# A change to a kernel

A Trainium2 kernel in Tile for eight cores. Each change is traced through the code before it is run; then its result is given, and at the end why.

## The inputs

From the reference program:

~~~python
D_MODEL = 2048
BATCH = 1
SEQ = 512
DEPTH = 1
MEM_LEN = 256
HEAD_DIM = 128
N_CONV_GROUPS = 4
CONV_W = N_CONV_GROUPS * HEAD_DIM
CONV_K = 31
N_FOX_HEADS = 8
FOX_W = N_FOX_HEADS * HEAD_DIM
N_MEM_HEADS = 4
MEM_W = N_MEM_HEADS * HEAD_DIM
MIX_W = CONV_W + FOX_W + MEM_W
Q_BLOCK = 128
EPS = 1e-6
FORGET_BIAS_INIT = 2.0
SPLITS = (
    CONV_W,
    2 * CONV_W,
    3 * CONV_W,
    3 * CONV_W + FOX_W,
    3 * CONV_W + 2 * FOX_W,
    3 * CONV_W + 3 * FOX_W,
    3 * CONV_W + 3 * FOX_W + N_FOX_HEADS,
    3 * CONV_W + 4 * FOX_W + N_FOX_HEADS,
    3 * CONV_W + 4 * FOX_W + N_FOX_HEADS + MEM_W,
)
D_IN = 3 * CONV_W + 4 * FOX_W + N_FOX_HEADS + 2 * MEM_W
kernel_name = "hybrid_conformer_fox_memory_layer"
_drawn_inputs = setup_float32
def setup_float32(seed: int = 0) -> dict:
    key = jax.random.key(0)
    ks = jax.random.split(key, 16)
    n = jax.random.normal
    f32 = jnp.float32
    return {
        "x": n(ks[0], (BATCH, SEQ, D_MODEL), f32),
        "mem": n(ks[1], (BATCH, MEM_LEN, D_MODEL), f32),
        "norm_g": 1.0 + 0.05 * n(ks[2], (DEPTH, D_MODEL), f32),
        "mem_norm_g": 1.0 + 0.05 * n(ks[3], (DEPTH, D_MODEL), f32),
        "w_in": n(ks[4], (DEPTH, D_MODEL, D_IN), f32) * D_MODEL ** -0.5,
        "b_f": FORGET_BIAS_INIT + 0.1 * n(ks[5], (DEPTH, N_FOX_HEADS), f32),
        "conv_w": n(ks[6], (DEPTH, CONV_K, CONV_W), f32) * CONV_K ** -0.5,
        "conv_b": 0.02 * n(ks[7], (DEPTH, CONV_W), f32),
        "conv_ln_g": 1.0 + 0.05 * n(ks[8], (DEPTH, CONV_W), f32),
        "conv_ln_b": 0.02 * n(ks[9], (DEPTH, CONV_W), f32),
        "w_conv_pw": n(ks[10], (DEPTH, CONV_W, CONV_W), f32) * CONV_W ** -0.5,
        "w_mem_kv": n(ks[11], (DEPTH, D_MODEL, 2 * MEM_W), f32) * D_MODEL ** -0.5,
        "w_out": n(ks[12], (DEPTH, MIX_W, D_MODEL), f32) * MIX_W ** -0.5,
        "final_g": 1.0 + 0.05 * n(ks[13], (D_MODEL,), f32),
    }
def setup_float32(seed=0):
    import zlib
    import numpy as np
    out = dict(_drawn_inputs(seed))
    spreads = {}
    factors = {'norm_g': 2.746,
     'mem_norm_g': 8.0,
     'b_f': 52.72,
     'conv_b': 7.977,
     'conv_ln_g': 5.575,
     'conv_ln_b': 36.416}
    for name, (base, spread) in spreads.items():
        noise = np.random.default_rng([zlib.crc32(name.encode()), seed]).standard_normal(out[name].shape)
        drawn = base * np.exp(spread * noise) if base else spread * noise
        out[name] = __import__('jax').numpy.asarray(drawn.astype(out[name].dtype))
    for name, factor in factors.items():
        out[name] = (out[name] * factor).astype(out[name].dtype)
    return out
def setup_inputs():
    return {k: jnp.asarray(v).astype(jnp.bfloat16) for k, v in setup_float32(0).items()}
~~~

## The kernel

This version passes the check below.

~~~python
from concourse import mybir
import concourse.bass as bass
from concourse.libnrt import PhysicalAddress, get_dma_mask_from_physical, logical_to_physical_core_id
BF = mybir.dt.bfloat16
F32 = mybir.dt.float32
I32 = mybir.dt.int32
ALU = mybir.AluOpType
ACTF = mybir.ActivationFunctionType
AX = mybir.AxisListType
ET = mybir.EngineType
EPS = 1e-6
AXES = ("core_a", "core_b", "hbm")
GROUPS = [list(range(8))]
D = 2048
FAR = 1e30
QSCALE = 128.0 ** -0.5
def input_shard_spec():
    return {
        "x": (None, None, AXES),
        "mem": (None, None, AXES),
        "norm_g": (None, AXES),
        "mem_norm_g": (None, AXES),
        "conv_w": (None, None, AXES),
        "conv_b": (None, AXES),
        "w_mem_kv": (None, None, AXES),
        "w_out": (None, None, AXES),
        "final_g": (AXES,),
    }
def kernel(tc, ins, outs):
    nc = tc.nc
    out = outs[0]
    V, A, P, T, SP = nc.vector, nc.scalar, nc.gpsimd, nc.tensor, nc.sync
    SYNC = mybir.DependencyInfo(mybir.DependencyClass.Sync, mybir.DependencyReason.DATA)
    with (
        tc.sbuf_pool(name="sb", bufs=1) as sb,
        tc.sbuf_pool(name="wk", bufs=2) as wk,
        tc.psum_pool(name="pp", bufs=2) as pp,
        tc.psum_pool(name="pm", bufs=4) as pm,
        tc.psum_pool(name="pz", bufs=1) as pz,
        tc.manual_schedule(engines={ET.PE, ET.DVE, ET.Activation, ET.Pool}),
    ):
        def st(shape, dt, name):
            return sb.tile(shape, dt, name=name, tag=name)
        def pmt(shape, dt, name):
            return pm.tile(shape, dt, name=name, tag="pm")
        xT = [st([128, 8, 512], BF, f"xT{i}") for i in range(2)]
        s_all = st([128, 8, 4], F32, "s_all")
        s_mem = st([128, 8, 2], F32, "s_mem")
        memT = [st([128, 8, 256], BF, f"memT{i}") for i in range(2)]
        u_all = st([128, 4, 64], BF, "u_all")
        cg_all = st([128, 4, 64], BF, "cg_all")
        f_all = st([128, 8, 2], BF, "f_all")
        kv_all = st([128, 8, 256], BF, "kv_all")
        mq_all = st([128, 8, 64], BF, "mq_all")
        yf_all = [st([128, 8, 128], BF, f"yf_all{i}") for i in range(4)]
        yc_all = st([128, 4, 8, 64], BF, "yc_all")
        ym_all = st([128, 4, 8, 64], BF, "ym_all")
        z_all = [st([128, 8, 256], BF, f"z_all{b}") for b in range(4)]
        zq = [st([128, 8, 4], BF, f"zq{b}") for b in range(4)]
        shared = [*xT, *xT, s_all, f_all, s_mem, *memT, u_all, cg_all, kv_all, mq_all, *yf_all, yc_all, ym_all, *z_all, *zq]
        xr = st([128, 4, 256], BF, "xr")
        gg = st([128, 4], BF, "gg")
        for i in range(2):
            SP.dma_start(out=xr[:, 2 * i:2 * i + 2, :], in_=ins["x"][0, i * 256:(i + 1) * 256, :].rearrange("(b p) c -> p b c", p=128))
            if i == 0:
                SP.dma_start(out=gg[:, 0:2], in_=ins["norm_g"][0, :].rearrange("(k p) -> p k", p=128))
        mr = st([128, 2, 256], BF, "mr")
        pida = A.partition_id()
        pid = SP.partition_id()
        w_in = ins["w_in"]
        late, late2, late3, late4 = [], [], [], []
        def wslice(dst, col, n):
            return SP.dma_start(out=dst, in_=w_in[0, :, bass.ds(col, n)].rearrange("(j p) c -> p j c", p=128))
        def whalf(eng, dst, col, n, kk):
            return eng.dma_start(out=dst[:, kk::2, :], in_=w_in[0, :, bass.ds(col, n)].rearrange("(r k p) c -> k p r c", k=2, p=128)[kk])
        def wt(n, name):
            return st([128, 16, n], BF, name)
        w_ab, w_q, w_k, w_v = wt(128, "w_ab"), wt(128, "w_q"), wt(128, "w_k"), wt(130, "w_v")
        w_cg, w_kv, w_mq, w_fg = wt(64, "w_cg"), wt(128, "w_kv"), wt(128, "w_mq"), wt(128, "w_fg")
        w_o = wt(256, "w_o")
        w_pw = st([128, 4, 512], BF, "w_pw")
        cw = st([128, 64], BF, "cw")
        gf = st([128, 256], BF, "gf")
        bf_t = st([128, 1], BF, "bf_t")
        cb_t = st([64, 1], BF, "cb_t")
        lng = st([128, 8], BF, "lng")
        V.memset(cw[:], 0.0)
        fc = st([128, 2, 8], BF, "fc")
        whalf(A, w_ab[:, :, 0:64], pida * 64, 64, 0)
        whalf(A, w_ab[:, :, 64:128], pida * 64 + 512, 64, 0)
        first = [whalf(SP, w_q[:], pid * 128 + 1536, 128, 0)]
        first.append(SP.dma_start(out=fc[:], in_=w_in[0, bass.ds(pid * 256, 256), 4608:4616].rearrange("(k p) c -> p k c", p=128)))
        second = [whalf(SP, w_k[:], pid * 128 + 2560, 128, 0),
                  whalf(SP, w_v[:, :, 0:128], pid * 128 + 3584, 128, 0)]
        third = [whalf(SP, w_ab[:, :, 0:64], pid * 64, 64, 1),
                 whalf(SP, w_ab[:, :, 64:128], pid * 64 + 512, 64, 1),
                 SP.dma_start(out=cw[0:31, :], in_=ins["conv_w"][0, :, :]),
                 whalf(SP, w_q[:], pid * 128 + 1536, 128, 1)]
        late.append(whalf(SP, w_k[:], pid * 128 + 2560, 128, 1))
        late.append(SP.dma_start(out=gg[:, 2:4], in_=ins["mem_norm_g"][0, :].rearrange("(k p) -> p k", p=128)))
        late.append(SP.dma_start(out=mr[:], in_=ins["mem"][0, :, :].rearrange("(b p) c -> p b c", p=128)))
        late.append(whalf(SP, w_v[:, :, 0:128], pid * 128 + 3584, 128, 1))
        late.append(SP.dma_start(out=cb_t[:], in_=ins["conv_b"][0, :].rearrange("(c o) -> c o", o=1)))
        late.append(wslice(w_cg[:], pid * 64 + 1024, 64))
        late.append(SP.dma_start(out=bf_t[:], in_=ins["b_f"][0:1, bass.ds(pid, 1)].to_broadcast([128, 1])))
        late.append(SP.dma_start(out=lng[:, 0:4], in_=ins["conv_ln_g"][0, :].rearrange("(p c) -> p c", c=4)))
        late.append(SP.dma_start(out=lng[:, 4:8], in_=ins["conv_ln_b"][0, :].rearrange("(p c) -> p c", c=4)))
        for kk, group in enumerate((late, late2)):
            group.append(SP.dma_start(out=w_kv[:, kk::2, :], in_=ins["w_mem_kv"][0, :, :].rearrange("(r k p) c -> k p r c", k=2, p=128)[kk]))
        late2.append(whalf(SP, w_mq[:], pid * 128 + 5640, 128, 0))
        late2.append(whalf(SP, w_mq[:], pid * 128 + 5640, 128, 1))
        late2.append(wslice(w_fg[:], pid * 128 + 4616, 128))
        late3.append(SP.dma_start(out=w_pw[:], in_=ins["w_conv_pw"][0, :, :].rearrange("(p c) o -> p c o", c=4)))
        late4.append(SP.dma_start(out=w_o[:, 0:4, :], in_=ins["w_out"][0, 0:512, :].rearrange("(p r) c -> p r c", r=4)))
        for i, n in ((4, 4), (8, 8)):
            late4.append(SP.dma_start(out=w_o[:, i:i + n, :], in_=ins["w_out"][0, i * 128:(i + n) * 128, :].rearrange("(j p) c -> p j c", p=128)))
        late4.append(SP.dma_start(out=gf[:], in_=ins["final_g"][:].rearrange("(o c) -> o c", o=1).to_broadcast([128, 256])))
        def after(group, ev, why):
            for i in group:
                tc.add_manual_dep(i.ins, ev.ins.name, SYNC, reason=why)
        ident = st([128, 128], BF, "ident")
        P.memset(ident[:], 0.0)
        P.affine_select(out=ident[:], in_=ident[:], pattern=[[-1, 128]], compare_op=ALU.not_equal,
                        fill=1.0, base=0, channel_multiplier=1)
        cmask = st([128, 128], BF, "cmask")
        P.memset(cmask[:], 0.0)
        P.affine_select(out=cmask[:], in_=cmask[:], pattern=[[-1, 128]], compare_op=ALU.is_ge,
                        fill=FAR, base=0, channel_multiplier=1)
        onesf = st([128, 128], F32, "onesf")
        V.memset(onesf[:], 1.0)
        ones_m = st([128, 128], BF, "ones_m")
        V.memset(ones_m[:], 1.0)
        U4 = [st([128, 544], BF, f"U4{g}") for g in range(2)]
        V.memset(U4[0][:], 0.0)
        warm = st([128, 1], F32, "warm")
        A.activation(warm[:], onesf[:, 0:1], ACTF.Sqrt)
        gT = st([128, 4], F32, "gT")
        V.tensor_copy(gT[:, 0:2], gg[:, 0:2])
        with tc.collective(replica_groups=GROUPS, shared_outs=[t[:] for t in shared], sems=len(shared) - 5) as cc:
            sems = list(cc.sems)
            def together(*sends):
                sem = sems.pop(0)
                inc = sum(cc.remote_dma_broadcast_einops(dst, src, remote_sem=sem, **kw) for dst, src, kw in sends)
                cc.wait_inc(sem, inc, acquire=[dst for dst, _, _ in sends])
            def bcast(dst, src, **kw):
                together((dst, src, kw))
            ALL = dict(repeat="R p f -> S p R f")
            BLK = dict(repeat="R p c f -> S p c R f")
            ROWS = dict(rearrange="R (a b) (S f) -> S (R a) b f", sizes={"a": 16, "b": 4, "f": 64})
            ssq = st([128, 6], F32, "ssq")
            sqj = st([128, 256], BF, "sqj")
            xg = [st([128, 512], BF, f"xg{kk}") for kk in range(2)]
            ps_t = {(kk, h): pmt([128, 2, 128], BF, f"ps_t{kk}{h}") for kk in range(2) for h in range(2)}
            xev = []
            def xput(kk, h):
                xev.append(V.tensor_scalar(xg[kk][:, h * 256:(h + 1) * 256], ps_t[kk, h][:].rearrange("p b f -> p (b f)"),
                                gT[:, kk:kk + 1], None, ALU.mult))
                more = [(s_all[:].bitcast(I32), ssq[:, 0:4].bitcast(I32), ALL)] if (kk, h) == (0, 1) else []
                together(*more, (xT[kk][:, :, h * 256:(h + 1) * 256], xg[kk][:, h * 256:(h + 1) * 256], ALL))
            def xtr(kk, h):
                for b in (2 * h, 2 * h + 1):
                    T.transpose(ps_t[kk, h][:, b - 2 * h, :], xr[:, b, kk * 128:(kk + 1) * 128], ident[:])
            ps_wm = pz.tile([128, 512], F32, name="ps_wm", tag="pz1")
            def pe_warm(n):
                for i in range(n):
                    T.matmul(ps_wm[:], lhsT=ones_m[:], rhs=U4[0][:, 0:512], start=True, stop=True)
            pe_warm(3)
            xtr(0, 0)
            xtr(0, 1)
            pe_warm(7)
            for b in range(2):
                A.activation(sqj[:], xr[:, b, :], ACTF.Square, accum_out=ssq[:, b:b + 1])
            xput(0, 0)
            after(first, xev[-1], "x goes first")
            sqk = st([128, 256], BF, "sqk")
            for b in range(2, 4):
                V.tensor_tensor_reduce(out=sqk[:], in0=xr[:, b, :], in1=xr[:, b, :], scale=1.0, scalar=0.0,
                                       op0=ALU.mult, op1=ALU.add, accum_out=ssq[:, b:b + 1])
            V.memset(U4[1][:], 0.0)
            xput(0, 1)
            after(second, xev[-1], "x goes first")
            ones32 = st([1, 512], F32, "ones32")
            V.memset(ones32[:], 1.0)
            id32 = st([128, 128], F32, "id32")
            V.tensor_copy(id32[:], ident[:])
            e4 = st([128, 32], BF, "e4")
            for t in range(4):
                V.tensor_copy(e4[32 * t:32 * t + 32, :], ident[32 * t:32 * t + 32, 32 * t:32 * t + 32])
            def mm(ps, w, src, lo, hi):
                for i in range(lo, hi):
                    kk, r = i // 8, i % 8
                    T.matmul(ps, lhsT=w[:, 2 * r + kk, :], rhs=src[kk][:, r, :], start=(i == 0), stop=(i == 15))
            def proj(w, name, lo=0, hi=16, ps=None):
                if ps is None:
                    ps = pp.tile([128, 512], F32, name=name, tag="pp")
                mm(ps[:], w, xT, lo, hi)
                return ps
            ps_ab = [pz.tile([128, 256], F32, name=f"ps_ab{h}", tag=f"pz{h}") for h in range(2)]
            def abmm(kk, h):
                for r in range(8):
                    T.matmul(ps_ab[h][:], lhsT=w_ab[:, 2 * r + kk, :], rhs=xT[kk][:, r, h * 256:(h + 1) * 256],
                             start=(kk == 0 and r == 0), stop=(kk == 1 and r == 7))
            ps_q = [pp.tile([128, 256], F32, name=f"ps_q{h}", tag="pp") for h in range(2)]
            def qmm(kk, h):
                for r in range(8):
                    T.matmul(ps_q[h][:], lhsT=w_q[:, 2 * r + kk, :], rhs=xT[kk][:, r, h * 256:(h + 1) * 256],
                             start=(kk == 0 and r == 0), stop=(kk == 1 and r == 7))
            ps_v = [pmt([128, 2, 129], F32, f"ps_v{hb}") for hb in range(2)]
            ps_R = pmt([128, 512], F32, "ps_R")
            ps_k = pmt([128, 512], F32, "ps_k")
            def vproj(b, kk):
                for r in range(8):
                    T.matmul(ps_v[b // 2][:, b % 2, :], lhsT=xT[kk][:, r, b * 128:(b + 1) * 128],
                             rhs=w_v[:, 2 * r + kk, 0:129], start=False, stop=(kk == 1 and b % 2 == 1 and r == 7))
            abmm(0, 0)
            xtr(1, 0)
            xtr(1, 1)
            for ps in ps_v:
                T.matmul(ps[:].rearrange("p b f -> p (b f)"), lhsT=ones_m[:], rhs=U4[0][:, 0:258], start=True, stop=False)
            qmm(0, 0)
            abmm(0, 1)
            qmm(0, 1)
            fs = st([128, 8, 2], BF, "fs")
            A.activation(fs[:], fc[:].rearrange("p k c -> p c k"), ACTF.Copy)
            bcast(f_all[:].rearrange("p r k -> p (r k)").bitcast(I32).rearrange("p (r f) -> p r f", r=8), fs[:].rearrange("p c k -> p (c k)").bitcast(I32),
                  rearrange="R p (S f) -> S p R f", sizes={"f": 1})
            A.activation(w_v[:, :, 128], f_all[:].rearrange("p r k -> p (r k)"), ACTF.Copy)
            xput(1, 0)
            after(third, xev[-1], "x goes first")
            rc = st([128, 4], F32, "rc")
            V.reduce_sum(rc[:, 0:4], s_all[:].rearrange("p r f -> p f r"), axis=AX.X)
            V.tensor_scalar(rc[:, 0:4], rc[:, 0:4], 1.0 / D, EPS, ALU.mult, ALU.add)
            A.activation(rc[:, 0:4], rc[:, 0:4], ACTF.Sqrt)
            A.activation(warm[:], onesf[:, 0:1], ACTF.Tanh)
            V.reciprocal(rc[:, 0:4], rc[:, 0:4])
            dg = st([128, 2, 4, 128], BF, "dg")
            rcb = st([128, 4], BF, "rcb")
            rcl = st([128, 4], F32, "rcl")
            V.tensor_copy(rcb[:], rc[:])
            V.tensor_tensor(out=rcl[:], in0=rc[:], in1=rcb[:], op=ALU.subtract)
            for i, part in enumerate((rcb, rcl)):
                V.tensor_tensor(out=dg[:, i], in0=ident[:].unsqueeze(1).to_broadcast([128, 4, 128]),
                                in1=part[:].unsqueeze(2).to_broadcast([128, 4, 128]), op=ALU.mult)
            rch = st([128, 4], F32, "rch")
            V.tensor_scalar(rch[:], rc[:], 0.5, None, ALU.mult)
            xput(1, 1)
            after(late, xev[-1], "x goes first")
            for b in range(4):
                P.memset(z_all[b][:, 1:8, :].bitcast(I32), 0)
                P.memset(zq[b][:, 1:8, :].bitcast(I32), 0)
            cbc = st([128, 512], F32, "cbc")
            P.partition_broadcast(cbc[:, 0:8], onesf[0:1, 0:8])
            proj(w_k, "ps_k", 0, 8, ps_k)
            pidt = T.partition_id()
            below = "a core index is below 8, so its quarter is 0 or 1"
            half, flip = [nc.s_assert_within(v >> 2, 0, 1, skip_runtime_bounds_check_because=below) for v in (pidt, 7 - pidt)]
            for b in range(4):
                vproj(b, 0)
            for i in range(2):
                T.matmul(ps_R[:], lhsT=ones_m[:], rhs=dg[:, i].rearrange("p b f -> p (b f)"), start=(i == 0), stop=(i == 1))
            R = st([128, 512], F32, "R")
            A.activation(R[:], ps_R[:], ACTF.Copy)
            idkv = st([128, 384], BF, "idkv")
            V.tensor_copy(idkv[:, 0:128], ident[:])
            cw4 = st([128, 2, 4, 32], BF, "cw4")
            V.tensor_copy(cw4[:], cw[:].rearrange("k (g c) -> k g c", g=2).unsqueeze(2).to_broadcast([128, 2, 4, 32]))
            abmm(1, 0)
            qmm(1, 0)
            abmm(1, 1)
            ps_cw = pz.tile([128, 2, 32], F32, name="ps_cw", tag="pz0")
            for g in range(2):
                T.matmul(ps_cw[:, g, :], lhsT=cw4[:, g, :, :].rearrange("k t c -> k (t c)"), rhs=ident[:, 0:32], start=True, stop=True)
            qmm(1, 1)
            ab = wk.tile([128, 512], F32, name="ab", tag="g")
            th = wk.tile([64, 512], F32, name="th", tag="t")
            u = st([64, 512], BF, "u")
            def gate_a(h):
                sl = slice(h * 256, (h + 1) * 256)
                V.tensor_tensor(out=ab[64:128, sl], in0=ps_ab[h][64:128, :], in1=R[64:128, sl], op=ALU.mult)
                A.activation(th[:, sl], ab[64:128, sl], ACTF.Tanh, scale=0.5)
                V.tensor_tensor(out=ab[0:64, sl], in0=ps_ab[h][0:64, :], in1=R[0:64, sl], op=ALU.mult)
            def gate_b(h):
                sl = slice(h * 256, (h + 1) * 256)
                V.scalar_tensor_tensor(out=u[:, sl], in0=th[:, sl], scalar=1.0, in1=ab[0:64, sl], op0=ALU.add, op1=ALU.mult)
                for g in range(2):
                    for t in range(4):
                        dst, src = U4[g][32 * t:32 * t + 32, h * 256 + 30 - t:h * 256 + 286 - t], u[32 * g:32 * g + 32, sl]
                        if 4 * g + t < 5:
                            V.tensor_copy(dst, src)
                        else:
                            A.activation(dst, src, ACTF.Copy)
            gate_a(0)
            gate_b(0)
            gate_a(1)
            cwT = st([128, 2, 8], F32, "cwT")
            for t in range(4):
                V.tensor_copy(cwT[32 * t:32 * t + 32, :, :], ps_cw[32 * t:32 * t + 32, :, t::4])
            taps = st([128, 16, 32], BF, "taps")
            V.tensor_tensor(out=taps[:], in0=e4[:].unsqueeze(1).to_broadcast([128, 16, 32]),
                            in1=cwT[:].rearrange("p g j -> p (g j)").unsqueeze(2).to_broadcast([128, 16, 32]), op=ALU.mult)
            gate_b(1)
            ps_mt = pz.tile([128, 2, 256], BF, name="ps_mt", tag="pz1")
            proj(w_k, "ps_k", 8, 16, ps_k)
            for kk in range(2):
                for b in range(2):
                    T.transpose(ps_mt[:, kk, b * 128:(b + 1) * 128], mr[:, b, kk * 128:(kk + 1) * 128], ident[:])
            V.tensor_copy(gT[:, 2:4], gg[:, 2:4])
            mg = [st([128, 256], BF, f"mg{kk}") for kk in range(2)]
            for kk in range(2):
                V.tensor_scalar(mg[kk][:], ps_mt[:, kk, :], gT[:, 2 + kk:3 + kk], None, ALU.mult)
            for b in range(2):
                A.activation(sqj[:], mr[:, b, :], ACTF.Square, accum_out=ssq[:, 4 + b:5 + b])
            ps_c = pz.tile([128, 256], F32, name="ps_c", tag="pz0")
            for jj in range(8):
                for h in range(2):
                    for g in range(2):
                        T.matmul(ps_c[h * 64 + g * 32:h * 64 + g * 32 + 32, :], lhsT=taps[:, g * 8 + jj, :],
                                 rhs=U4[g][:, 4 * jj + h * 256:4 * jj + h * 256 + 256], start=(jj == 0), stop=(jj == 7))
            cb32 = st([64, 1], F32, "cb32")
            V.tensor_copy(cb32[:], cb_t[:])
            u_c = st([64, 512], BF, "u_c")
            for h in range(2):
                ev = V.tensor_scalar(u_c[:, h * 256:(h + 1) * 256], ps_c[h * 64:(h + 1) * 64, :], 0.5, cb32[:, 0:1], ALU.mult, ALU.add)
            msem = sems.pop(0)
            whole = dict(remote_sem=msem, repeat="R p f -> S p R f")
            inc = cc.remote_dma_broadcast_einops(s_mem[:].bitcast(I32), ssq[:, 4:6].bitcast(I32), **whole)
            inc += cc.remote_dma_broadcast_einops(memT[0][:], mg[0][:], **whole)
            bcast(u_all[:], u_c[:], **ROWS)
            inc += cc.remote_dma_broadcast_einops(memT[1][:], mg[1][:], **whole)
            cc.wait_inc(msem, inc, acquire=[s_mem[:], memT[0][:], memT[1][:]])
            after(late2, ev, "u goes first")
            qT = st([128, 512], BF, "qT")
            for h in range(2):
                sl = slice(h * 256, (h + 1) * 256)
                V.scalar_tensor_tensor(out=qT[:, sl], in0=ps_q[h][:], scalar=-QSCALE, in1=R[:, sl], op0=ALU.mult, op1=ALU.mult)
            kT = st([128, 512], BF, "kT")
            V.tensor_tensor(out=kT[:], in0=ps_k[:], in1=R[:], op=ALU.mult)
            v_sb = st([128, 4, 128], BF, "v_sb")
            fz = st([128, 4], F32, "fz")
            bf32 = st([128, 1], F32, "bf32")
            V.tensor_copy(bf32[:], bf_t[:])
            ln32 = st([128, 8], F32, "ln32")
            V.tensor_copy(ln32[:], lng[:])
            vproj(0, 1)
            vproj(1, 1)
            for b in range(2):
                A.activation(v_sb[:, b, :], ps_v[0][:, b, 0:128], ACTF.Copy, scale=rch[:, b:b + 1])
            V.tensor_tensor(out=fz[:, 0:2], in0=ps_v[0][:, :, 128], in1=rc[:, 0:2], op=ALU.mult)
            vproj(2, 1)
            vproj(3, 1)
            ps_m = pmt([128, 128], F32, "ps_m")
            for c in range(4):
                T.matmul(ps_m[:, 0:64], lhsT=ones_m[:], rhs=u_all[:, c, :], start=(c == 0), stop=(c == 3))
            ud = st([128, 4, 64], F32, "ud")
            mu = st([128, 64], F32, "mu")
            usq = st([128, 4, 64], BF, "usq")
            V.tensor_tensor(out=fz[:, 2:4], in0=ps_v[1][:, :, 128], in1=rc[:, 2:4], op=ALU.mult)
            V.tensor_scalar(fz[:], fz[:], bf32[:, 0:1], None, ALU.add)
            na = st([128, 4], F32, "na")
            V.scalar_tensor_tensor(out=na[:], in0=fz[:], scalar=-1.0, in1=fz[:], op0=ALU.mult, op1=ALU.min)
            V.tensor_scalar(mu[:], ps_m[:, 0:64], -1.0 / 512, None, ALU.mult)
            V.tensor_tensor(out=ud[:], in0=u_all[:], in1=mu[:].unsqueeze(1).to_broadcast([128, 4, 64]), op=ALU.add)
            V.tensor_tensor(out=usq[:], in0=ud[:], in1=ud[:], op=ALU.mult)
            rm = st([128, 2], F32, "rm")
            V.reduce_sum(rm[:], s_mem[:].rearrange("p r f -> p f r"), axis=AX.X)
            V.tensor_scalar(rm[:], rm[:], 1.0 / D, EPS, ALU.mult, ALU.add)
            ee = st([128, 4], F32, "ee")
            A.activation(ee[:], na[:], ACTF.Exp)
            ln = st([128, 4], F32, "ln")
            A.activation(ln[:], ee[:], ACTF.Ln, bias=1.0)
            A.activation(rm[:], rm[:], ACTF.Ln)
            for b in range(2, 4):
                A.activation(v_sb[:, b, :], ps_v[1][:, b - 2, 0:128], ACTF.Copy, scale=rch[:, b:b + 1])
            lf = st([128, 4], F32, "lf")
            lpb = st([1, 512], F32, "lpb")
            lrow = st([1, 512], F32, "lrow")
            V.scalar_tensor_tensor(out=lf[:], in0=fz[:], scalar=0.0, in1=ln[:], op0=ALU.min, op1=ALU.subtract)
            A.dma_start(out=lpb[0:1, :].rearrange("o (p b) -> o p b", b=4), in_=lf[:, 0:4])
            ps_cg = pp.tile([128, 256], F32, name="ps_cg", tag="pp")
            for i in range(16):
                kk, r = i // 8, i % 8
                for h in range(2):
                    T.matmul(ps_cg[h * 64:(h + 1) * 64, :], lhsT=w_cg[:, 2 * r + kk, :], rhs=xT[kk][:, r, h * 256:(h + 1) * 256],
                             start=(i == 0), stop=(i == 15))
            for c in range(4):
                T.matmul(ps_m[:, 64:128], lhsT=ones_m[:], rhs=usq[:, c, :], start=(c == 0), stop=(c == 3))
            rv = st([128, 64], F32, "rv")
            V.tensor_scalar(rv[:], ps_m[:, 64:128], 1.0 / 512, EPS, ALU.mult, ALU.add)
            A.activation(rv[:], rv[:], ACTF.Ln)
            A.activation(rm[:], rm[:], ACTF.Exp, scale=-0.5)
            rpb = st([1, 256], F32, "rpb")
            A.dma_start(out=rpb[0:1, :].rearrange("o (p b) -> o p b", b=2), in_=rm[:, 0:2])
            A.activation(rv[:], rv[:], ACTF.Exp, scale=-0.5)
            A.activation(lrow[:].rearrange("o (b p) -> o b p", b=4), lpb[:].rearrange("o (p b) -> o b p", b=4), ACTF.Copy)
            cg = st([64, 512], BF, "cg")
            for h in range(2):
                V.tensor_tensor(out=cg[:, h * 256:(h + 1) * 256], in0=ps_cg[h * 64:(h + 1) * 64, :],
                                in1=R[h * 64:(h + 1) * 64, h * 256:(h + 1) * 256], op=ALU.mult)
            csem = sems.pop(0)
            inc = cc.remote_dma_broadcast_einops(cg_all[:], cg[:], remote_sem=csem, **ROWS)
            PT = st([128, 4, 512], BF, "PT")
            nm = st([128, 4], F32, "nm")
            rl = st([128, 4], F32, "rl")
            pes = [None] * 4
            pss = [None] * 4
            def scores(qb):
                n = (qb + 1) * 128
                ps_s = pmt([128, 512], F32, f"ps_s{qb}")
                T.matmul(ps_s[:, 0:n], lhsT=qT[:, qb * 128:n], rhs=kT[:, 0:n], start=True, stop=False)
                T.matmul(ps_s[:, qb * 128:n], lhsT=ident[:], rhs=cmask[:], start=False, stop=True)
                pss[qb] = ps_s
            def soft(qb):
                n = (qb + 1) * 128
                ps_s = pss[qb]
                s_sb = wk.tile([128, 512], F32, name="s_sb", tag="s_sb", bufs=4)
                V.tensor_tensor_reduce(out=s_sb[:, 0:n], in0=cbc[:, 0:n], in1=ps_s[:, 0:n], scale=1.0, scalar=3.0e38,
                                       op0=ALU.add, op1=ALU.min, accum_out=nm[:, qb:qb + 1])
                pe = wk.tile([128, 512], BF, name="pe", tag="pe", bufs=4)
                A.activation(pe[:, 0:n], s_sb[:, 0:n], ACTF.Exp, scale=-1.0, bias=nm[:, qb:qb + 1], accum_out=rl[:, qb:qb + 1])
                pes[qb] = pe
            def normp(qb):
                n = (qb + 1) * 128
                if qb % 2 == 0:
                    V.reciprocal(rl[:, qb:qb + 2], rl[:, qb:qb + 2])
                if qb < 2:
                    V.tensor_scalar(pes[qb][:, 0:n], pes[qb][:, 0:n], rl[:, qb:qb + 1], None, ALU.mult)
                else:
                    A.activation(pes[qb][:, 0:n], pes[qb][:, 0:n], ACTF.Copy, scale=rl[:, qb:qb + 1])
            pps = [None] * 4
            def probsT(qb):
                ps_p = pmt([128, 4, 128], BF, f"ps_p{qb}")
                for kb in range(qb + 1):
                    T.transpose(ps_p[:, kb, :], pes[qb][:, kb * 128:(kb + 1) * 128], ident[:])
                pps[qb] = ps_p
            def putP(qb):
                V.tensor_copy(PT[:, 0:qb + 1, qb * 128:(qb + 1) * 128], pps[qb][:, 0:qb + 1, :])
            def rgate(src, name):
                t = st([128, 4, 64], F32, "t" + name)
                A.activation(t[:], src, ACTF.Tanh, scale=0.5)
                s_ = st([128, 4, 64], F32, "s" + name)
                V.scalar_tensor_tensor(out=s_[:], in0=t[:], scalar=1.0, in1=src, op0=ALU.add, op1=ALU.mult)
                return s_
            ps_kv = pp.tile([128, 256], F32, name="ps_kv", tag="pp")
            mm(ps_kv[:], w_kv, memT, 0, 16)
            crow = st([1, 512], F32, "crow")
            V.tensor_tensor_scan(out=crow[:], data0=ones32[:], data1=lrow[:], initial=0.0, op0=ALU.mult, op1=ALU.add)
            P.partition_broadcast(cbc[:], crow[:])
            Rm = st([128, 256], F32, "Rm")
            P.partition_broadcast(Rm[:], rpb[:])
            scores(0)
            scores(1)
            ps_mq = proj(w_mq, "ps_mq", 0, 2)
            V.tensor_tensor(out=idkv[:, 128:384].rearrange("q (b p) -> q b p", b=2), in0=ps_kv[:].rearrange("q (b p) -> q b p", b=2),
                            in1=Rm[:].rearrange("q (p b) -> q b p", b=2), op=ALU.mult)
            soft(0)
            soft(1)
            proj(w_mq, "ps_mq", 2, 9, ps_mq)
            kv = st([128, 256], BF, "kv")
            ps_kt = pmt([128, 2, 128], F32, "ps_kt")
            for mb in range(2):
                T.matmul(ps_kt[:, mb, :], lhsT=idkv[:, bass.ds(half * (128 * (mb + 1)), 128)],
                         rhs=idkv[:, bass.ds(flip * (128 * (mb + 1)), 128)], start=True, stop=True)
            ev = A.activation(kv[:], ps_kt[:].rearrange("p b f -> p (b f)"), ACTF.Copy)
            inc += cc.remote_dma_broadcast_einops(kv_all[:], kv[:], remote_sem=csem, **ALL)
            cc.wait_inc(csem, inc, acquire=[cg_all[:], kv_all[:]])
            after(late3, ev, "keys go first")
            V.tensor_tensor(out=ud[:], in0=ud[:], in1=rv[:].unsqueeze(1).to_broadcast([128, 4, 64]), op=ALU.mult)
            V.tensor_tensor(out=ud[:], in0=ud[:], in1=ln32[:, 0:4].unsqueeze(2).to_broadcast([128, 4, 64]), op=ALU.mult)
            V.tensor_tensor(out=ud[:], in0=ud[:], in1=ln32[:, 4:8].unsqueeze(2).to_broadcast([128, 4, 64]), op=ALU.add)
            ut = st([128, 4, 64], F32, "ut")
            A.activation(ut[:], ud[:], ACTF.Tanh, scale=0.5)
            us = st([128, 4, 64], BF, "us")
            V.scalar_tensor_tensor(out=us[:], in0=ut[:], scalar=1.0, in1=ud[:], op0=ALU.add, op1=ALU.mult)
            normp(0)
            normp(1)
            proj(w_mq, "ps_mq", 9, 16, ps_mq)
            mq = st([128, 512], BF, "mq")
            ev = V.tensor_tensor(out=mq[:], in0=ps_mq[:], in1=R[:], op=ALU.mult)
            after(late4, ev, "queries go first")
            bcast(mq_all[:], mq[:], rearrange="R p (S f) -> S p R f", sizes={"f": 64})
            scores(2)
            scores(3)
            tgc = st([128, 4, 64], F32, "tgc")
            A.activation(tgc[:], cg_all[:], ACTF.Tanh, scale=0.5)
            soft(2)
            soft(3)
            sgc = st([128, 4, 64], F32, "sgc")
            V.scalar_tensor_tensor(out=sgc[:], in0=tgc[:], scalar=1.0, in1=cg_all[:], op0=ALU.add, op1=ALU.mult)
            normp(2)
            normp(3)
            ps_w = pz.tile([128, 4, 64], F32, name="ps_w", tag="pz1")
            def pconv():
                for co in range(4):
                    for ci in range(4):
                        T.matmul(ps_w[:, co, :], lhsT=w_pw[:, ci, co::4], rhs=us[:, ci, :], start=(ci == 0), stop=(ci == 3))
            def yconv():
                y_c = st([128, 4, 64], BF, "y_c")
                V.scalar_tensor_tensor(out=y_c[:], in0=ps_w[:], scalar=0.25, in1=sgc[:], op0=ALU.mult, op1=ALU.mult)
                bcast(yc_all[:], y_c[:], repeat="R p c f -> S p c R f")
            ps_fg = [pp.tile([128, 256], F32, name=f"ps_fg{h}", tag="pp") for h in range(2)]
            fg = wk.tile([128, 512], F32, name="fg", tag="g")
            ft = wk.tile([128, 512], F32, name="ft", tag="t")
            fo = st([128, 512], F32, "fo")
            y_f = st([128, 512], BF, "y_f")
            def fgmm(h, lo, hi):
                for i in range(lo, hi):
                    kk, r = i // 8, i % 8
                    T.matmul(ps_fg[h][:], lhsT=w_fg[:, 2 * r + kk, :], rhs=xT[kk][:, r, h * 256:(h + 1) * 256],
                             start=(i == 0), stop=(i == 15))
            def fgate(h):
                sl = slice(h * 256, (h + 1) * 256)
                V.tensor_tensor(out=fg[:, sl], in0=ps_fg[h][:], in1=R[:, sl], op=ALU.mult)
                A.activation(ft[:, sl], fg[:, sl], ACTF.Tanh, scale=0.5)
            fgmm(0, 0, 14)
            nm2 = st([128, 2], F32, "nm2")
            rl2 = st([128, 2], F32, "rl2")
            pe2 = st([128, 2, 256], BF, "pe2")
            PTm = st([128, 2, 2, 128], BF, "PTm")
            ps_ms = pmt([128, 2, 256], F32, "ps_ms")
            for h in range(4):
                t = h % 2
                T.matmul(ps_ms[t * 64:(t + 1) * 64, h // 2, :], lhsT=mq_all[:, h, :], rhs=kv_all[:, h, :], start=True, stop=True)
            V.reduce_max(nm2[:], ps_ms[:], axis=AX.X)
            V.tensor_scalar(nm2[:], nm2[:], -QSCALE, None, ALU.mult)
            for i in range(2):
                A.activation(pe2[:, i, :], ps_ms[:, i, :], ACTF.Exp, scale=QSCALE, bias=nm2[:, i:i + 1], accum_out=rl2[:, i:i + 1])
            fgmm(0, 14, 16)
            probsT(0)
            probsT(1)
            putP(0)
            putP(1)
            pconv()
            fgate(0)
            yconv()
            V.reciprocal(rl2[:], rl2[:])
            for i in range(2):
                V.tensor_scalar(pe2[:, i, :], pe2[:, i, :], rl2[:, i:i + 1], 0.5, ALU.mult, ALU.mult)
            fgmm(1, 0, 6)
            probsT(2)
            probsT(3)
            ps_o = [pp.tile([128, 256], F32, name="ps_o0", tag="pp"), pmt([128, 256], F32, "ps_o1")]
            def values(qb):
                for kb in range(qb + 1):
                    T.matmul(ps_o[qb // 2][:, (qb % 2) * 128:(qb % 2) * 128 + 128], lhsT=v_sb[:, kb, :],
                             rhs=PT[:, kb, qb * 128:(qb + 1) * 128], start=(kb == 0), stop=(kb == qb))
            def fox_o(h):
                sl = slice(h * 256, (h + 1) * 256)
                V.tensor_tensor(out=fo[:, sl], in0=fg[:, sl], in1=ps_o[h][:], op=ALU.mult)
            def fox_y(qb):
                sl = slice(qb * 128, (qb + 1) * 128)
                V.scalar_tensor_tensor(out=y_f[:, sl], in0=ft[:, sl], scalar=1.0, in1=fo[:, sl], op0=ALU.add, op1=ALU.mult)
                return yf_all[qb][:], y_f[:, sl], ALL
            values(0)
            values(1)
            fgmm(1, 6, 8)
            ps_mp = pmt([128, 2, 2, 128], BF, "ps_mp")
            for i in range(2):
                for mb in range(2):
                    T.transpose(ps_mp[:, mb, i, :], pe2[:, i, mb * 128:(mb + 1) * 128], ident[:])
            A.activation(PTm[:], ps_mp[:], ACTF.Copy)
            fox_o(0)
            together(fox_y(0))
            yf1 = fox_y(1)
            inc = cc.remote_dma_broadcast_einops(yf1[0], yf1[1], remote_sem=sems[0], **ALL)
            putP(2)
            putP(3)
            fgmm(1, 8, 13)
            def split(pool, tags, b):
                return [(pool.tile([128, hi - lo], F32, name=f"ps_z{b}{lo}", tag=t), lo, hi) for t, lo, hi in zip(tags, (0, 192), (192, 256))]
            ps_z = [split(pz, ("pz0", "pz1"), 0)]
            def zres(b):
                for part in ps_z[b]:
                    T.matmul(part[0][:], lhsT=ident[:], rhs=xr[:, b, part[1]:part[2]], start=True, stop=False)
            zres(0)
            ps_om = pmt([128, 4, 64], F32, "ps_om")
            for h in range(4):
                for mb in range(2):
                    T.matmul(ps_om[:, h, :], lhsT=kv_all[:, 4 + h, mb * 128:(mb + 1) * 128],
                             rhs=PTm[:, mb, h // 2, (h % 2) * 64:(h % 2) * 64 + 64], start=(mb == 0), stop=(mb == 1))
            sgm = rgate(mq_all[:, 4:8, :], "gm")
            y_m = st([128, 4, 64], BF, "y_m")
            V.tensor_tensor(out=y_m[:], in0=ps_om[:], in1=sgm[:], op=ALU.mult)
            inc += cc.remote_dma_broadcast_einops(ym_all[:], y_m[:], remote_sem=sems[0], **BLK)
            cc.wait_inc(sems.pop(0), inc, acquire=[yf1[0], ym_all[:]])
            fgmm(1, 13, 16)
            values(2)
            values(3)
            fgate(1)
            fox_o(1)
            together(fox_y(2), fox_y(3))
            A.activation(warm[:], onesf[:, 0:1], ACTF.Sqrt)
            ps_z.append(split(pp, ("pp", "pp"), 1))
            ps_z.append(split(pm, ("pm", "pm"), 2))
            ps_z.append(split(pm, ("pm", "pm"), 3))
            def zrow(b, part, src, base, last=False):
                ps, lo, hi = part
                for c in range(4):
                    T.matmul(ps[:], lhsT=src[:, c, 2 * b:2 * b + 2, :].rearrange("p r f -> p (r f)"),
                             rhs=w_o[:, base + c, lo:hi], start=False, stop=(last and c == 3))
            def zconv(b):
                if b:
                    zres(b)
                for part in ps_z[b]:
                    zrow(b, part, yc_all, 0)
            def zfox(b, part):
                ps, lo, hi = part
                for r in range(8):
                    T.matmul(ps[:], lhsT=yf_all[b][:, r, :], rhs=w_o[:, 4 + r, lo:hi], start=False, stop=False)
            def zsquare(b, i):
                ps, lo, hi = ps_z[b][i]
                zj = wk.tile([128, 256], BF, name="zj", tag="zj")
                A.activation(zj[:, lo:hi], ps[:], ACTF.Square, accum_out=zq[b][:, 0, 2 * i:2 * i + 2].bitcast(F32))
            def zgain(b, i):
                ps, lo, hi = ps_z[b][i]
                V.tensor_tensor(out=z_all[b][:, 0, lo:hi], in0=ps[:], in1=gf[:, lo:hi], op=ALU.mult)
            zsem = [[sems.pop(0) for _ in range(2)] for _ in range(4)]
            zloc = sems.pop(0)
            epst = st([128, 1], F32, "epst")
            V.memset(epst[:], EPS)
            def zmm(b):
                if b == 0:
                    for part in ps_z[b]:
                        zfox(b, part)
                    zconv(1)
                    zconv(2)
                for i, part in enumerate(ps_z[b]):
                    if b:
                        zfox(b, part)
                    zrow(b, part, ym_all, 12, last=True)
            def zsend(b):
                for arm in tc.SwitchCoreId([ET.Pool], n=256):
                    rank = arm.logical % 8
                    base = arm.logical - rank
                    phys = [logical_to_physical_core_id(base + r, arm.node_id_4 & 1, trn_type="TRN2") for r in range(8)]
                    masks = [get_dma_mask_from_physical(p, phys[0]) for p in phys]
                    to = PhysicalAddress.from_phys(phys[0])
                    values = [z_all[b][:]] if b == 0 else [z_all[b][:, :, 0:192], z_all[b][:, :, 192:256]]
                    pieces = [(zq[b][:], zsem[b][0])] + [(v, zsem[b][-1]) for v in values]
                    if rank == 0:
                        for sem in zsem[b]:
                            mine = [ap for ap, sm in pieces if sm is sem]
                            cc.wait_inc(sem, len(mine) * sum(m.bit_count() for m in masks[1:]), acquire=mine)
                    else:
                        for ap, sem in pieces:
                            cc.remote_dma(ap[:, rank, :].bitcast(I32), ap[:, 0, :].bitcast(I32), remote_sem=sem,
                                          pid=to.pnc, routing_id=to.rid, dma_engine_mask=masks[rank], local_sem=zloc)
                        if b == 3:
                            cc.wait_inc(zloc, 11 * masks[rank].bit_count(),
                                        acquire_for_writing=[t[:, 0, :] for t in (*z_all, *zq)], block_collective=True)
            obs, sds = [], []
            def total(b):
                s1 = wk.tile([128, 1], F32, name="s1", tag="s1", bufs=4)
                V.reduce_sum(s1[:], zq[b][:].bitcast(F32), axis=AX.XY)
                sds.append(s1)
            def root(b):
                A.activation(sds[b][:], sds[b][:], ACTF.Sqrt, scale=1.0 / D, bias=epst[:])
            def recip(b):
                V.reciprocal(sds[b][:], sds[b][:])
                obs.append(wk.tile([128, 8, 256], BF, name="ob", tag="ob", bufs=4))
            def final(b, lo, hi):
                V.tensor_scalar(obs[b][:, lo:hi, :], z_all[b][:, lo:hi, :], sds[b][:, 0:1], None, ALU.mult)
            zconv(0)
            zmm(0)
            zsquare(0, 0)
            zgain(0, 1)
            zgain(0, 0)
            zsquare(0, 1)
            zsend(0)
            zmm(1)
            zsquare(1, 0)
            zgain(1, 0)
            zsquare(1, 1)
            zgain(1, 1)
            zsend(1)
            zmm(2)
            total(0)
            root(0)
            recip(0)
            zsquare(2, 0)
            zsquare(2, 1)
            final(0, 0, 4)
            zgain(2, 0)
            zgain(2, 1)
            zsend(2)
            zconv(3)
            total(1)
            root(1)
            final(0, 4, 8)
            recip(1)
            final(1, 0, 8)
            total(2)
            zmm(3)
            zsquare(3, 0)
            zsquare(3, 1)
            root(2)
            zgain(3, 0)
            zgain(3, 1)
            zsend(3)
            recip(2)
            final(2, 0, 8)
            total(3)
            root(3)
            recip(3)
            final(3, 0, 2)
            final(3, 2, 8)
            with tc.If(pid == 0):
                for b, lo, hi in ((0, 0, 4), (0, 4, 8), (1, 0, 8), (2, 0, 8), (3, 0, 2), (3, 2, 8)):
                    SP.dma_start(out=out[0, b * 128:(b + 1) * 128, lo * 256:hi * 256], in_=obs[b][:, lo:hi, :].rearrange("p r c -> p (r c)"))
~~~

## The check

Each version is built for the chip and then run in the instruction-level simulator with its race detector on. The run must end, and the outputs must be finite and agree with the reference within bounds. A version can fail by a data race, a semaphore race, a deadlock, NaN or inf, wrong values, a read of memory that it has not written, or a refusal by the build. The simulator fills memory that was never written with NaN and refuses most reads of bytes that still belong to an earlier tile. Tile gives a tile its slot at its first write; tiles of one tag take their slots in the order in which the code first writes them, while other ready work may be reordered; a deadlock over slots is found when the kernel is built.

## Change 1, to the kernel above

~~~diff
--- before.py
+++ after.py
@@ -68,7 +68,7 @@
         pida = A.partition_id()
         pid = SP.partition_id()
         w_in = ins["w_in"]
-        late, late2, late3, late4 = [], [], [], []
+        late, late2, late2b, late2c, late4 = [], [], [], [], []
         def wslice(dst, col, n):
             return SP.dma_start(out=dst, in_=w_in[0, :, bass.ds(col, n)].rearrange("(j p) c -> p j c", p=128))
         def whalf(eng, dst, col, n, kk):
@@ -108,9 +108,9 @@
         for kk, group in enumerate((late, late2)):
             group.append(SP.dma_start(out=w_kv[:, kk::2, :], in_=ins["w_mem_kv"][0, :, :].rearrange("(r k p) c -> k p r c", k=2, p=128)[kk]))
         late2.append(whalf(SP, w_mq[:], pid * 128 + 5640, 128, 0))
-        late2.append(whalf(SP, w_mq[:], pid * 128 + 5640, 128, 1))
-        late2.append(wslice(w_fg[:], pid * 128 + 4616, 128))
-        late3.append(SP.dma_start(out=w_pw[:], in_=ins["w_conv_pw"][0, :, :].rearrange("(p c) o -> p c o", c=4)))
+        late2b.append(whalf(SP, w_mq[:], pid * 128 + 5640, 128, 1))
+        late2c.append(wslice(w_fg[:], pid * 128 + 4616, 128))
+        late4.append(SP.dma_start(out=w_pw[:], in_=ins["w_conv_pw"][0, :, :].rearrange("(p c) o -> p c o", c=4)))
         late4.append(SP.dma_start(out=w_o[:, 0:4, :], in_=ins["w_out"][0, 0:512, :].rearrange("(p r) c -> p r c", r=4)))
         for i, n in ((4, 4), (8, 8)):
             late4.append(SP.dma_start(out=w_o[:, i:i + n, :], in_=ins["w_out"][0, i * 128:(i + n) * 128, :].rearrange("(j p) c -> p j c", p=128)))
@@ -374,8 +374,9 @@
             lf = st([128, 4], F32, "lf")
             lpb = st([1, 512], F32, "lpb")
             lrow = st([1, 512], F32, "lrow")
-            V.scalar_tensor_tensor(out=lf[:], in0=fz[:], scalar=0.0, in1=ln[:], op0=ALU.min, op1=ALU.subtract)
+            ev = V.scalar_tensor_tensor(out=lf[:], in0=fz[:], scalar=0.0, in1=ln[:], op0=ALU.min, op1=ALU.subtract)
             A.dma_start(out=lpb[0:1, :].rearrange("o (p b) -> o p b", b=4), in_=lf[:, 0:4])
+            after(late2b, ev, "gates go first")
             ps_cg = pp.tile([128, 256], F32, name="ps_cg", tag="pp")
             for i in range(16):
                 kk, r = i // 8, i % 8
@@ -387,9 +388,10 @@
             rv = st([128, 64], F32, "rv")
             V.tensor_scalar(rv[:], ps_m[:, 64:128], 1.0 / 512, EPS, ALU.mult, ALU.add)
             A.activation(rv[:], rv[:], ACTF.Ln)
-            A.activation(rm[:], rm[:], ACTF.Exp, scale=-0.5)
+            ev = A.activation(rm[:], rm[:], ACTF.Exp, scale=-0.5)
             rpb = st([1, 256], F32, "rpb")
             A.dma_start(out=rpb[0:1, :].rearrange("o (p b) -> o p b", b=2), in_=rm[:, 0:2])
+            after(late2c, ev, "row scales go first")
             A.activation(rv[:], rv[:], ACTF.Exp, scale=-0.5)
             A.activation(lrow[:].rearrange("o (b p) -> o b p", b=4), lpb[:].rearrange("o (p b) -> o b p", b=4), ACTF.Copy)
             cg = st([64, 512], BF, "cg")
@@ -454,7 +456,7 @@
                             in1=Rm[:].rearrange("q (p b) -> q b p", b=2), op=ALU.mult)
             soft(0)
             soft(1)
-            proj(w_mq, "ps_mq", 2, 9, ps_mq)
+            proj(w_mq, "ps_mq", 2, 12, ps_mq)
             kv = st([128, 256], BF, "kv")
             ps_kt = pmt([128, 2, 128], F32, "ps_kt")
             for mb in range(2):
@@ -463,7 +465,6 @@
             ev = A.activation(kv[:], ps_kt[:].rearrange("p b f -> p (b f)"), ACTF.Copy)
             inc += cc.remote_dma_broadcast_einops(kv_all[:], kv[:], remote_sem=csem, **ALL)
             cc.wait_inc(csem, inc, acquire=[cg_all[:], kv_all[:]])
-            after(late3, ev, "keys go first")
             V.tensor_tensor(out=ud[:], in0=ud[:], in1=rv[:].unsqueeze(1).to_broadcast([128, 4, 64]), op=ALU.mult)
             V.tensor_tensor(out=ud[:], in0=ud[:], in1=ln32[:, 0:4].unsqueeze(2).to_broadcast([128, 4, 64]), op=ALU.mult)
             V.tensor_tensor(out=ud[:], in0=ud[:], in1=ln32[:, 4:8].unsqueeze(2).to_broadcast([128, 4, 64]), op=ALU.add)
@@ -473,7 +474,7 @@
             V.scalar_tensor_tensor(out=us[:], in0=ut[:], scalar=1.0, in1=ud[:], op0=ALU.add, op1=ALU.mult)
             normp(0)
             normp(1)
-            proj(w_mq, "ps_mq", 9, 16, ps_mq)
+            proj(w_mq, "ps_mq", 12, 16, ps_mq)
             mq = st([128, 512], BF, "mq")
             ev = V.tensor_tensor(out=mq[:], in0=ps_mq[:], in1=R[:], op=ALU.mult)
             after(late4, ev, "queries go first")
@@ -529,13 +530,13 @@
             probsT(1)
             putP(0)
             putP(1)
-            pconv()
             fgate(0)
             yconv()
             V.reciprocal(rl2[:], rl2[:])
             for i in range(2):
                 V.tensor_scalar(pe2[:, i, :], pe2[:, i, :], rl2[:, i:i + 1], 0.5, ALU.mult, ALU.mult)
             fgmm(1, 0, 6)
+            pconv()
             probsT(2)
             probsT(3)
             ps_o = [pp.tile([128, 256], F32, name="ps_o0", tag="pp"), pmt([128, 256], F32, "ps_o1")]
~~~

### Trace

1. Hunks in the order of the diff.
- The list `late3` goes; `late2b` and `late2c` appear.
- The `w_mq` second half moves to `late2b`, `w_fg` to `late2c`, `w_pw` to `late4`.
- `ev` is bound to the write of `lf`, and `after(late2b, ev, ...)` is added.
- `ev` is bound to the Exp on `rm`, and `after(late2c, ev, ...)` is added.
- The query projection is split as 2..12 and 12..16 in place of 2..9 and 9..16, in bank `ps_mq` of tag "pp".
- `after(late3, ev, "keys go first")` is removed.
- `pconv()` moves from before `fgate(0)` and `yconv()` to after `fgmm(1, 0, 6)`. It writes `ps_w` (tag "pz1") and reads `w_pw` and `us`.

2. Names. Is any use of `late3` left? It had one append, now `late4.append(SP.dma_start(out=w_pw[:], ...`, and one `after`, removed. `late2b` and `late2c` are both in the five-name assignment, which has five lists. Every group has its `after`: `late` after `xput(1, 1)`, `late2` after `u_c`, `late2b` at `lf`, `late2c` at `rm`, `late4` at `mq`. No name fails.

3. Can the new dependencies form a cycle? `late2b` loads `w_mq[:, 1::2, :]` after `lf`. `lf` needs `fz` and `ln`. `fz` comes from `ps_v`, `rc` and `bf32`, so from `w_v`, `xT`, `f_all`, `s_all` and `bf_t`; `ln` comes from Exp and Ln of `na`. None of these needs odd blocks of `w_mq`. `late2c` loads `w_fg` after `rm`'s Exp, which needs `s_mem` through `reduce_sum`, not `w_fg`. `late4` with `w_pw` waits for `mq`, which needs `ps_mq` and `R`; `ps_mq` needs both halves of `w_mq`, and those wait only for `u_c` and `lf`. SP meets them in the order `late2`, `late2b`, `late2c`, `late4`, and their events occur in that program order. No cycle.

4. The rebinding of `ev`. `after(late2, ev, "u goes first")` is called before the `lf` line, so it keeps the `u_c` event. Later, `ev = A.activation(kv[:], ...)` has no reader left, and `ev = V.tensor_tensor(out=mq[:], ...)` is rebound immediately before `after(late4, ...)`. Each group receives the event intended for it.

5. The projection split. `mm` uses `kk, r = i // 8, i % 8` and block `2 * r + kk`. For i = 0 and 1 it reads blocks 0 and 2, with start at i = 0. The middle call runs i = 2..11: i = 7 reads block 14, i = 8 reads block 1, i = 11 reads block 7. The last runs i = 12..15, blocks 9 to 15, stop at 15. All 16 blocks occur once. Block 1 comes from `late2b`, and Tile orders the DMA write before the matmul. Between the calls, PE writes `ps_kt`, `ps_s0` and `ps_s1` from pool `pm`; `ps_mq` keeps its own "pp" bank, so no `start` there touches its bits.

6. Does PE waiting longer in 2..12 block `kv`? The `ps_kt` matmuls now follow i = 11 on PE, so they also wait for the second half of `w_mq`, whose event `lf` lies earlier. `lf` needs no later PE work. This is a delay and not a cycle.

7. Now the `pconv()` move. The text after the change reads, in order: `putP(1)`, `fgate(0)`, `yconv()`, `V.reciprocal(rl2[:], rl2[:])`, two `tensor_scalar` on `pe2`, `fgmm(1, 0, 6)`, `pconv()`. Both are plain Python functions that trace instructions when called. `yconv` traces `V.scalar_tensor_tensor(out=y_c[:], in0=ps_w[:], scalar=0.25, in1=sgc[:], ...)` and then `bcast(yc_all[:], y_c[:], ...)`. Who has written `ps_w` by then? The only writer in the file is `T.matmul(ps_w[:, co, :], ...)` inside `pconv`, and `pconv` is called once, afterwards.

8. Could the dependency tracking still put the matmuls first? Dependencies come from accesses in the order traced. When the read is traced there is no earlier write of `ps_w`, so no read-after-write edge arises. The later matmuls get at most a write-after-read edge on that read, which pins the wrong order. DVE is also in `manual_schedule`, so its program order keeps the read before `fox_o(0)` and `putP(2)`.

9. What would the read find? `ps_w` is `[128, 4, 64]` F32 under tag "pz1" with one buffer. The tag's earlier tiles are `ps_wm`, `ps_ab1` and `ps_mt`; `ps_mt` is the last, read when `mg` is made. A tile receives its slot at its first write, and `ps_w` has had none. So the read is either of a tile without an owner of those bytes, or of bytes still belonging to `ps_mt`, whose BF16 extent of 1024 bytes per partition matches `ps_w`'s 4*64*4 = 1024. Either way the operand is not data of `ps_w`.

10. Does the consequence stop earlier than values? `y_c` goes through `bcast` into `yc_all`, which `zconv` would multiply into the output. A refusal or failure at the read comes before that. A builder could also notice a tile read with no slot and stop there, or fail to schedule it. The printed lines do not show which form it reports.

11. The remaining effect of the move: `us` is complete earlier, `w_pw` is loaded after `mq`, and each group of four `ci` has its own start and stop on disjoint columns. `fgmm(1, 0, 6)` before it uses `ps_fg[1]`, tag "pp". These are sound in themselves.

12. Weighing. The load regrouping and the projection split hold. The certain fault, on every schedule, is that `yconv()` reads `ps_w` before `pconv()`, its only writer, has been traced. The forecast is a read of memory that was never written or belongs to the earlier `ps_mt`; a build-time deadlock over the missing slot or a plain build refusal is the lesser possibility.

Verdict before the run: it reads memory that it has not written, or goes out of bounds (chance of passing: 2 in 100).

### Result

The version read memory that it had not written, or went out of bounds.

~~~text
concourse.bass_interp.WorkerFailure: Worker process crashed during simulation: 1 (exit code 1), 2 (exit code 1), 4 (exit code 1), 5 (exit code 1), 6 (exit code 1), 7 (exit code 1), 8 (exit code 1)
Worker 1 raised RuntimeError: Attempt to read data for psum tensor ps_w_750 (id: 26) accessed memory that's potentially conflicting with
- ps_mt_462 (line 302, id: 15)
(The other workers' errors are in this exception's `raised`, and on stderr.)
~~~

## Trying a fix

Steps 7 to 9 found this fault. The message's ps_w_750 (id 26) is the `ps_w` that `yconv()` reads, and ps_mt_462 (line 302, id 15) is the earlier "pz1" tile. Moving `yconv()` behind `pconv()` keeps the later place of the convolution matmuls.

~~~diff
--- before.py
+++ after.py
@@ -532,5 +532,4 @@
             putP(1)
             fgate(0)
-            yconv()
             V.reciprocal(rl2[:], rl2[:])
             for i in range(2):
@@ -538,4 +537,5 @@
             fgmm(1, 0, 6)
             pconv()
+            yconv()
             probsT(2)
             probsT(3)
~~~

The read of `ps_w` now follows its sixteen matmuls, so it has a slot and data. The broadcast of `y_c` still takes its semaphore before `fox_y(0)`, so the count of slots is unchanged. DVE waits at `yconv()` for PE, but `fgmm(1, 0, 6)` and `pconv()` need only earlier DVE work and loads. `ps_w` is released before `zres(0)` reuses "pz1". A fault hidden in the regrouped loads is the remaining risk. Chance of passing: 93 in 100.

The patched version passed the check.

The run confirms the patch, though not on a chip. It cures the fault and keeps the later `pconv()` and the regrouped loads; it gives up forming `y_c` ahead of the two `pe2` products. The forecast's "need only earlier DVE work and loads" is false: `us` also takes `ut` from ScalarE, and `fgmm` reads `xT`, which the cores broadcast. These too are traced earlier, so the conclusion stands. No hunk was tested alone.

## Why change 1 failed

The deciding rule is the check's: a tile takes its slot at its first write, and most reads of bytes that still belong to an earlier tile are refused, this VectorE read of `ps_w` among them. Before the change, `pconv()` stood ahead of `fgate(0)` and `yconv()`, so the matmuls were traced first and the read depended on them.

A chip would be harmed: by the code, `y_c` would be formed from whatever that bank held, not the convolution, then broadcast to `yc_all` and multiplied into the output by `zconv` (not run).

The trace in hindsight. The forecast was right, and by the true cause. Step 7 decided it by asking who had written `ps_w` before `yconv()`, and step 9 named the earlier tile. Steps 7 and 9 hold.

One clause of step 5 is false: `scores(0)` and `scores(1)` write `ps_s0` and `ps_s1` before the first `ps_mq` call, so between the calls PE writes only `ps_kt`. Its conclusion stands, since `ps_kt` lies in pool `pm` and not in the bank of `ps_mq`. Step 6 presents the wait of the `ps_kt` matmuls for the second half of `w_mq` as an effect of the new split, but the old call 2..9 already read block 1 at i = 8 ahead of them. Its conclusion of no cycle stands.

The result settles the doubt in steps 10 and 12: the program was built and the simulator refused the read, so neither a slot deadlock nor a build refusal came first. The patched version keeps the regrouped loads and the new projection split, which agrees with the conclusions of steps 3 to 6 as far as the check goes.

To carry over. When a change moves a call to a helper that writes a PSUM tile, find every helper that reads the tile and check that its call still comes later, above all where a one-buffer tag leaves an earlier tile in the slot.
